# A change to a kernel

A Trainium2 kernel in Tile. Each change is traced through the code before it is run; then its result is given, and at the end why.

## The inputs

From the reference program:

~~~python
D_MODEL = 1024
BATCH = 1
SEQ = 256
DEPTH = 2
N_A = DEPTH // 2
N_B = DEPTH - N_A
D_FF = 2816
LRU_WIDTH = D_MODEL
LRU_BLOCKS = 4
LRU_BW = LRU_WIDTH // LRU_BLOCKS
CONV_W = 4
LRU_C = 8.0
N_HEADS = 16
HEAD_DIM = 64
D_ATTN = N_HEADS * HEAD_DIM
Q_BLOCK = 128
EPS = 1e-6
GRID_W = 64
CTX_LEN = 256
FOUR_GROUPS = 4
FOUR_GC = D_MODEL // 8
FOUR_WIDTH = FOUR_GROUPS * FOUR_GC
NA_HEADS = 8
NA_HEAD_DIM = D_MODEL // 16
NA_WIDTH = NA_HEADS * NA_HEAD_DIM
NA_WIN_ROWS = 8
NA_WIN_COLS = 16
POOL_SIZES = (2, 4, 8, 16)
POOL_GC = D_MODEL // len(POOL_SIZES)
MLP_HIDDEN = 4 * D_MODEL
N_MOD = 6
RMS_EPS = 1e-6
N_EVEN = (DEPTH + 1) // 2
N_ODD = DEPTH // 2
_drawn_inputs = setup_inputs
def setup_inputs(seed=0):
    out = dict(first_inputs(seed))
    for name, value in second_inputs(seed + 1).items():
        if name != "x":
            out[name + "_2"] = value
    return out
def setup_inputs(seed=0):
    import zlib
    import numpy as np
    out = dict(_drawn_inputs(seed))
    spreads = {}
    factors = {'ffn1_norm': 8.0,
     'mix_norm': 4.568,
     'a_b_r': 8.0,
     'a_b_i': 8.0,
     'kv_norm': 5.112,
     'k_norm': 8.0,
     'q_norm': 8.0,
     'ffn2_norm': 8.0,
     'norm1_g_2': 7.466,
     'norm2_g_2': 14.7,
     'q_norm_g_2': 24.853,
     'k_norm_g_2': 8.0,
     'rpb_2': 64.0,
     'pool_scale_2': 28.168}
    for name, (base, spread) in spreads.items():
        noise = np.random.default_rng([zlib.crc32(name.encode()), seed]).standard_normal(out[name].shape)
        drawn = base * np.exp(spread * noise) if base else spread * noise
        out[name] = __import__('jax').numpy.asarray(drawn.astype(out[name].dtype))
    for name, factor in factors.items():
        out[name] = (out[name] * factor).astype(out[name].dtype)
    return out
~~~

## The kernel

This version passes the check below. Parts that the changes do not touch are left out, as marked.

~~~python
from contextlib import ExitStack
import numpy as np
import concourse.bass as bass
import concourse.tile as tile
from concourse import mybir
F32 = mybir.dt.float32
F32R = mybir.dt.float32r
AF = mybir.ActivationFunctionType
ALU = mybir.AluOpType
AX = mybir.AxisListType
P = 128
S = 256
D = 1024
DFF = 2816
HID = 4096
EPS = 1e-6
BIG = 1e30
FLUSH_AT = 4
FLUSH_T = 6
TAIL = 1
AHEAD = 600
ACT, ACC = 38, 1
LS, LN = (2, 3), (2, 3)
PIN_E, PIN_M = -2, -2
PIECE = 1024
EVEN_LOAD, EVEN_PART = (6, 2), (9, 2)
STICK_LOAD, STICK_PART, STICK_Q = (8, 3), (13, 1), 2
def _chunks(n):
    out = []
    c = 0
    while c < n:
        w = min(512, n - c)
        out.append((c, w))
        c += w
    return out
def _groups(rows, w):
    kt, per = rows // P, 2048 // w
    return [(k, min(per, kt - k)) for k in range(0, kt, per)]
def _pack_tile(w, k0, nk, c0, wd):
    return w[k0 * P : (k0 + nk) * P, c0 : c0 + wd].reshape(nk, P, wd).transpose(1, 0, 2).reshape(P, nk * wd)
def _plan(rows, cols):
    off, plan = 0, []
    for c0, wd in _chunks(cols):
        parts = []
        for k0, nk in _groups(rows, wd):
            parts.append((k0, nk, off))
            off += P * nk * wd
        plan.append((c0, wd, parts))
    return plan, off
def _pack(w):
    plan, total = _plan(*w.shape)
    out = np.empty(total, w.dtype)
    for c0, wd, parts in plan:
        for k0, nk, off in parts:
            out[off : off + P * nk * wd] = _pack_tile(w, k0, nk, c0, wd).reshape(-1)
    return out
def _col(v):
    return np.asarray(v).reshape(-1, P).T
def _turned(x):
    return np.ascontiguousarray(x.T.reshape(4, 2, P, S).transpose(0, 2, 1, 3).reshape(4 * P, 2 * S))
_WEIGHTS = {}
# ... lines 62 to 75 left out
_VECS = {}
def _vec_table():
    names = []
    for l in range(2):
        names += [(f"ffn1_norm{l}", 8), (f"mix_norm{l}", 8), (f"ffn2_norm{l}", 8), (f"norm1{l}", 8), (f"norm2{l}", 8)]
        names += [(f"b_mod{l}", 48)]
    names += [("kv_norm", 8), ("conv_w", 32), ("conv_b", 8), ("b_r", 8), ("b_i", 8), ("lam", 8)]
    names += [("pool_scale", 8), ("k_norm", 1), ("q_norm", 1), ("k_norm2", 1), ("q_norm2", 1)]
    off = 0
    for n, w in names:
        _VECS[n] = (off, w)
        off += w
    return off
_NV = _vec_table()
def _layout(inputs):
# ... lines 91 to 101 left out
    def put(name, cols):
        o, w = _VECS[name]
        vec[:, o : o + w] = cols
# ... lines 105 to 118 left out
    for name, src in (("k_norm", "k_norm"), ("q_norm", "q_norm"), ("k_norm2", "k_norm_g_2"), ("q_norm2", "q_norm_g_2")):
        v = g[src].reshape(-1)
        put(name, np.concatenate([v, v]).reshape(P, 1))
    a["vec"] = vec
    for name, src in (("wr", "a_w_r"), ("wi", "a_w_i")):
        a[name] = np.ascontiguousarray(g[src][0].reshape(4, 2, P, 256).transpose(2, 0, 1, 3).reshape(P, 2048))
    a["wpool"] = np.ascontiguousarray(g["w_pool_2"][0].reshape(4, 2, P, 256).transpose(2, 0, 1, 3).reshape(P, 2048))
    rpb = g["rpb_2"][0]
    q = np.arange(64)
# ... lines 128 to 130 left out
    dc = np.clip(k[None, :] - q[:, None] + 15, 0, 30)
    bias = np.empty((2, 64, 8, 6, 64), np.float32)
    for rp in range(2):
        for s in range(6):
            bias[rp, :, :, s, :] = np.where(inside[:, None, :], rpb[:, 5 + s - rp, :][:, dc].transpose(1, 0, 2), -BIG)
    bias = bias.reshape(P, 2, 4, 384)
    a["rpb"] = np.concatenate([bias[:, :, :2], np.zeros((P, 2, 1, 384), np.float32), bias[:, :, 2:]], axis=2).reshape(P, 2 * 5 * 384)
    i = np.arange(P)
    ident = np.eye(P, dtype=np.float32)
    flip = ident[::-1]
    stick = np.zeros((P, 3, P), np.float32)
    hidden = np.where(i[:, None] + i[None, :] <= 127, -BIG, 0.0)
    stick[:, 0, :] = hidden
    stick[:, 2, :] = hidden
    n = np.arange(S)
    ang = 2.0 * np.pi * (np.outer(n, n) % S) / S
    fn = np.concatenate([np.cos(ang), np.sin(ang)], axis=1) / np.sqrt(S * P)
    fn = fn.reshape(2, P, 2 * S).transpose(1, 0, 2).reshape(P, 4 * S)
    angc = 2.0 * np.pi * (np.outer(i, i) % P) / P
    fc = np.concatenate([np.cos(angc), -np.sin(angc)], axis=1)
    pool = np.zeros((4, S, S))
    for gi, w in enumerate((2, 4, 8, 16)):
        lo, hi = np.clip(n - w // 2, 0, S), np.clip(n + w - w // 2, 0, S)
        for t in range(S):
            pool[gi, lo[t] : hi[t], t] = 1.0 / (hi[t] - lo[t])
            pool[gi, t, t] -= 1.0
    pool = pool.reshape(4, 2, P, S).transpose(2, 0, 1, 3).reshape(P, 8 * S)
    a["con"] = np.concatenate([ident, flip, stick.reshape(P, 3 * P)], axis=1).astype(np.float32)
    a["dft"] = np.concatenate([fn.astype(np.float32), g["w_four_2"][0].transpose(1, 0, 2).reshape(P, 512), fc.astype(np.float32)], axis=1)
    a["pool"] = pool.astype(np.float32)
    return a
def v2(t):
    return t.rearrange("p (b n) -> p b n", b=2)
class _Kernel:
    def __init__(self, ctx, tc, dram, out, stop=None):
        self.tc, self.nc, self.dram, self.out, self.stop = tc, tc.nc, dram, out, stop
        pool = lambda name, bufs, **k: ctx.enter_context(tc.tile_pool(name=name, bufs=bufs, **k))
        self.const = pool("const", 1)
        self.raw_p = pool("raw", 4)
        self.hi_p = pool("hi", 4)
# ... lines 171 to 173 left out
        self.junk_p = pool("junk", 1)
        self.sm_p = pool("sm", 6)
        self.ps = pool("ps", 6, space=bass.MemoryType.PSUM)
        self.pt = pool("pt", 2, space=bass.MemoryType.PSUM)
        self.background = []
        self.deferred = []
        self.marks = []
    def vec(self, name, k=0, n=None):
        o, w = _VECS[name]
        return self.vecs[:, o + k : o + (w if n is None else k + n)]
    def slot(self, name, dtype=F32, shape=(P, 512)):
        return self.act_p.tile(list(shape), dtype, tag="a", name=name)
    def pair(self):
        return self.slot("ah", F32R), self.slot("al", F32R)
    def behind(self, ins):
        return self.tc.issue_after(ins.ins)
    def ahead(self):
        return self.tc.high_priority(AHEAD)
    def next_chunk(self, name, i):
        return self.chunk(name, i, self.marks[-2:-1])
    def bank(self, name="mm"):
        return self.ps.tile([P, 512], F32, tag="mm", name=name)
    def tbank(self, name="tr"):
        return self.pt.tile([P, 512], F32, tag="tr", name=name)
    def split(self, src, hi, lo, engine=None):
        nc = self.nc
        nc.scalar.activation(out=hi, in_=src, func=AF.Copy)
        (engine or nc.vector).tensor_tensor(out=lo, in0=src, in1=hi.bitcast(F32), op=ALU.subtract)
    def raw(self, name, off, n):
        t = self.raw_p.tile([P, 2048], F32, tag="raw", name="raw")
        self.nc.sync.dma_start(t[:, :n], self.dram[name][off : off + P * n].rearrange("(p n) -> p n", p=P))
        return t
    def wsplit(self, t, n):
        hi = self.hi_p.tile([P, 2048], F32R, tag="hi", name="hi")
        lo = self.lo_p.tile([P, 2048], F32R, tag="lo", name="lo")
        for i in range(0, n, PIECE):
            sl = slice(i, min(n, i + PIECE))
            self.split(t[:, sl], hi[:, sl], lo[:, sl])
        return hi, lo
# ... lines 213 to 226 left out
    def chunk(self, name, i, pins=(), rider=None):
        _, rows, cols = _WEIGHTS[name][1:]
        plan, _ = _plan(rows, cols)
        _, wd, parts = plan[i]
        return wd, self.parts(name, parts, wd, pins, rider)
    def shifted_chunk(self, name, i, sh):
        acc = self.acc_p.tile([P, 512], F32, tag="acc", name="acc")
        def rider(k, w):
            with self.ahead():
                self.scaled_sum(acc, w, sh[:, k : k + 1], k == 0)
        return self.chunk(name, i, rider=rider), acc
    def scaled_sum(self, acc, w, s, first):
        if first:
            self.nc.vector.tensor_scalar(out=acc, in0=w, scalar1=s, scalar2=None, op0=ALU.mult)
        else:
            self.nc.vector.scalar_tensor_tensor(out=acc, in0=w, scalar=s, in1=acc, op0=ALU.mult, op1=ALU.add)
    def chunk_ff(self, name, part, c, pins=()):
        base = part * P * (D // P) * DFF
        c0, wd = _chunks(DFF)[c]
        parts = [(k0, nk, base + P * (D // P) * c0 + P * k0 * wd) for k0, nk in _groups(D, wd)]
        return wd, self.parts(name, parts, wd, pins)
    def mm_token(self, ps, a, t, w, first, last):
        nc = self.nc
        k, wh, wl = w
        ah, al = a[k // 2]
        o = (k % 2) * S + t * P
        ah, al = ah[:, o : o + P], al[:, o : o + P]
        nc.tensor.matmul(ps, lhsT=ah, rhs=wh, start=first, stop=False)
        nc.tensor.matmul(ps, lhsT=ah, rhs=wl, start=False, stop=False)
        nc.tensor.matmul(ps, lhsT=al, rhs=wh, start=False, stop=last)
    def mm_turned(self, ps, a, b, w, first, last):
        nc = self.nc
        k, wh, wl = w
        ah, al = a[k // 2]
        o = (k % 2) * S
        ah, al = ah[:, o : o + S], al[:, o : o + S]
        wh, wl = wh[:, b * P : (b + 1) * P], wl[:, b * P : (b + 1) * P]
        ps = ps[:, (b % 2) * S : (b % 2 + 1) * S]
        mm = lambda lhsT, rhs, start, stop: nc.tensor.matmul(ps, lhsT=lhsT, rhs=rhs, start=start, stop=stop, skip_group_check=True)
        mm(wh, ah, first, False)
        mm(wh, al, False, False)
        mm(wl, ah, False, last)
    def defer(self, fn):
        self.deferred.append(fn)
    def flush(self, n=None):
        todo, self.deferred = self.deferred[:n], self.deferred[len(self.deferred[:n]):]
        for fn in todo:
            fn()
    def stages(self, n, *fns, fill=None):
        fill = fill or {}
        for i in range(n + max(lag for _, lag in fns)):
            if i:
                self.flush()
            for fn, lag in reversed(fns):
                if 0 <= i - lag < n:
                    fn(i - lag)
            for fn in fill.get(i, ()):
                fn()
    def unit(self, a, t, chunk, name="mm"):
        wd, ws = chunk
        ps = self.bank(name)
        n = len(self.deferred)
        for i, w in enumerate(ws):
            if i == min(FLUSH_AT, len(ws) - 1):
                self.flush(n)
            self.mm_token(ps[:, :wd], a, t, w, i == 0, i == len(ws) - 1)
        return ps
    def lead_units(self, a, chunk, name="mm"):
        wd, ws = chunk
        ps = [self.bank(name), self.bank(name)]
        for k2 in range(len(ws) // 2):
            if k2 >= 2:
                self.flush()
            for t in range(2):
                for w in ws[2 * k2 : 2 * k2 + 2]:
                    self.mm_token(ps[t][:, :wd], a, t, w, w[0] == 0, w[0] == len(ws) - 1)
        return ps
    def turned(self, a, chunk, done, name="mm", lead=False):
        wd, ws = chunk
        nb = wd // S
# ... lines 307 to 327 left out
    def transpose4(self, src, n=4):
        ps = self.tbank()
        for j in range(n):
            self.nc.tensor.transpose(ps[:, j * P : (j + 1) * P], src[:, j * P : (j + 1) * P], self.ident)
        return ps
    def split_tr(self, src, dst, half, t):
        ps = self.transpose4(src)
        for j in range(2):
            if t == 0:
                dst[2 * half + j] = self.pair()
            tr = ps[:, j * S : (j + 1) * S].rearrange("p (b n) -> p b n", b=2)
            hi, lo = (v2(z)[:, :, t * P : (t + 1) * P] for z in dst[2 * half + j])
            self.split(tr, hi, lo)
    def squares(self, k2, src):
        sq = self.slot("sq")
        self.nc.scalar.activation(out=sq, in_=src, func=AF.Square)
        if k2 == 0:
            self.acc_sq = sq
        else:
            self.nc.gpsimd.tensor_tensor(out=self.acc_sq, in0=self.acc_sq, in1=sq, op=ALU.add)
    def fold(self, sq):
        self.nc.gpsimd.tensor_tensor(out=sq[:, 0:S], in0=sq[:, 0:S], in1=sq[:, S : 2 * S], op=ALU.add)
        return sq[:, 0:S]
    def rstd(self, parts, tag="rs"):
        nc = self.nc
        ps = self.tbank()
# ... lines 354 to 358 left out
        ms = self.sm_p.tile([P, 2], F32, tag="ms", name="ms")
        rs = self.sm_p.tile([P, 2], F32, tag=tag, name="rs")
# ... lines 361 to 366 left out
    def spread(self, diag):
        ps = self.tbank()
        self.nc.tensor.matmul(ps[:, 0:S], lhsT=self.ones, rhs=diag[:, 0:S], start=True, stop=True)
        return ps[:, 0:S]
    def later_norm(self, parts, want, done):
        def one():
            with self.ahead():
                rs, diag = self.rstd(parts)
            if not want:
                done(rs, None)
                return
            def two():
                r = self.slot("R")
                with self.ahead():
                    self.nc.scalar.activation(out=r[:, 0:S], in_=self.spread(diag), func=AF.Copy)
                    done(rs, r[:, 0:S])
            self.defer(two)
        self.defer(one)
    def gained(self, src, k2, gain, turn=False):
        nc = self.nc
        hi, lo = self.pair()
        for b in range(2):
            g = gain[:, 2 * k2 + b : 2 * k2 + b + 1]
            sl = slice(b * S, (b + 1) * S)
            s = src[:, sl][:, ::-1] if turn else src[:, sl]
            nc.scalar.activation(out=hi[:, sl], in_=s, func=AF.Copy, scale=g)
            nc.vector.scalar_tensor_tensor(
                out=lo[:, sl], in0=s, scalar=g, in1=hi[:, sl].bitcast(F32), op0=ALU.mult, op1=ALU.subtract
            )
        return hi, lo
    def set_norm(self, rs, r):
        self.rs, self.R = rs, r
    def prep(self, gain, k2, xT, want=True):
        xT[k2] = self.gained(self.x[k2], k2, self.vec(gain))
        self.squares(k2, self.x[k2])
        if k2 == 3:
            self.later_norm([self.fold(self.acc_sq)], want, self.set_norm)
    def load(self):
        nc = self.nc
        con = self.const.tile([P, 5 * P], F32, name="con")
        self.x = [self.const.tile([P, 512], F32, name=f"x{k}") for k in range(4)]
        self.vecs = self.const.tile([P, _NV], F32, name="vecs")
        nc.scalar.dma_start(self.vecs, self.dram["vec"])
        for k in range(4):
            nc.sync.dma_start(self.x[k], self.dram["x"][k * P : (k + 1) * P])
        nc.scalar.dma_start(con, self.dram["con"])
        self.mhalf = self.const.tile([P, 16], F32, name="mhalf")
        nc.gpsimd.memset(self.mhalf, -0.5)
        self.ones = self.const.tile([P, P], F32, name="ones")
        nc.gpsimd.memset(self.ones, 1.0)
        self.ident = con[:, 0:P]
        self.flip = con[:, P : 2 * P]
        self.stick_mask = con[:, 2 * P : 5 * P].rearrange("p (b n) -> p b n", b=3)
    def tick(self):
        if self.background:
            self.background.pop(0)()
    def residual(self, k2, ps, scale):
        nc = self.nc
        x = self.x[k2]
        if isinstance(scale, float):
            nc.vector.scalar_tensor_tensor(out=x, in0=ps, scalar=scale, in1=x, op0=ALU.mult, op1=ALU.add)
            return
        for b in range(2):
            sl = slice(b * S, (b + 1) * S)
            nc.vector.scalar_tensor_tensor(
                out=x[:, sl], in0=ps[:, sl], scalar=scale[:, 2 * k2 + b : 2 * k2 + b + 1], in1=x[:, sl], op0=ALU.mult, op1=ALU.add
            )
    def by_token(self, out, ps, op=ALU.mult):
        self.nc.vector.tensor_tensor(out=v2(out), in0=v2(ps), in1=self.R.unsqueeze(1).to_broadcast([P, 2, S]), op=op)
    def ffn(self, a_name, b_name, xT, after, before=None, inject=None, first=False):
        nc = self.nc
        nch = len(_chunks(DFF))
        hT, s_ = [None] * (DFF // S), {}
        def gate_done(c, j, ps):
            s = s_[j] = self.slot("s")
            self.by_token(s, ps)
            nc.scalar.activation(out=s, in_=s, func=AF.Silu)
            nc.gpsimd.tensor_tensor(out=v2(s), in0=v2(s), in1=self.R.unsqueeze(1).to_broadcast([P, 2, S]), op=ALU.mult)
        def up_done(c, j, ps):
            s = s_.pop(j)
            nc.vector.tensor_tensor(out=s, in0=ps, in1=s, op=ALU.mult)
            hi, lo = hT[2 * c + j] = self.pair()
            self.split(s, hi, lo)
# ... lines 450 to 463 left out
        self.gemm2(b_name, hT, 0.5, after)
    def gemm2(self, name, aT, scale, after):
        _, rows, cols = _WEIGHTS[name][1:]
        plan, _ = _plan(rows, cols)
        np_ = len(plan[0][2])
        marks = self.marks[-2:]
        lead = np_ - min(TAIL, np_)
        order = [(i, j) for i in range(lead) for j in range(2)] + [(i, j) for j in range(2) for i in range(lead, np_)]
        step = 0
        for h in range(2):
            _, wd, parts = plan[h]
            banks, tiles = [None, None], {}
            for i, j in order:
# ... lines 477 to 488 left out
                if i == np_ - 1:
                    self.residual(2 * h + j, banks[j], scale)
                    after(2 * h + j)
    def gemm2_parts(self, name, aT, scale, after):
        _, rows, cols = _WEIGHTS[name][1:]
        plan, _ = _plan(rows, cols)
        tiles = {}
        def load(h, i, pins=()):
            _, wd, parts = plan[h]
            tiles[h, i] = self.parts(name, parts[i : i + 1], wd, pins)
        def part(h, i, j):
            n = len(self.deferred)
            ps = self.bank("o")
            if (h, i) not in tiles:
                load(h, i)
            ws = tiles[h, i]
            for b in range(2):
                for w in ws:
                    self.mm_turned(ps, aT, 2 * j + b, w, w is ws[0], w is ws[-1])
            self.flush(n)
            self.residual(2 * h + j, ps, scale)
            if i == len(plan[h][2]) - 1:
                after(2 * h + j)
        return load, part
    def decay_rate(self):
        nc = self.nc
        t = lambda n: self.const.tile([P, 8], F32, name=n)
        lam = self.vec("lam")
        neg, ab, q, den, z, z2, acc = (t(f"lam{i}") for i in range(7))
        self.rate4, self.rate8 = t("rate4"), t("rate8")
        nc.gpsimd.tensor_scalar(out=neg, in0=lam, scalar1=-1.0, scalar2=None, op0=ALU.mult)
        nc.vector.tensor_tensor(out=ab, in0=neg, in1=lam, op=ALU.max)
        nc.scalar.activation(out=q, in_=ab, func=AF.Sigmoid, scale=-1.0)
        nc.gpsimd.tensor_scalar(out=den, in0=q, scalar1=-1.0, scalar2=2.0, op0=ALU.mult, op1=ALU.add)
        nc.vector.reciprocal(out=den, in_=den)
        nc.gpsimd.tensor_tensor(out=z, in0=q, in1=den, op=ALU.mult)
        nc.gpsimd.tensor_tensor(out=z2, in0=z, in1=z, op=ALU.mult)
        nc.gpsimd.memset(acc, 2.0 / 19)
        for n in range(8, -1, -1):
            nc.gpsimd.tensor_tensor(out=acc, in0=acc, in1=z2, op=ALU.mult)
            nc.gpsimd.tensor_scalar(out=acc, in0=acc, scalar1=2.0 / (2 * n + 1), scalar2=None, op0=ALU.add)
        nc.gpsimd.tensor_tensor(out=acc, in0=acc, in1=z, op=ALU.mult)
        nc.gpsimd.tensor_scalar(out=neg, in0=neg, scalar1=0.0, scalar2=None, op0=ALU.max)
        nc.gpsimd.tensor_tensor(out=acc, in0=acc, in1=neg, op=ALU.add)
        nc.gpsimd.tensor_scalar(out=self.rate4, in0=acc, scalar1=4.0, scalar2=None, op0=ALU.mult)
        nc.gpsimd.tensor_scalar(out=self.rate8, in0=acc, scalar1=-8.0, scalar2=None, op0=ALU.mult)
    def const_raw(self, name, n, width):
        per = 2048 // width
        out = []
        for i in range(0, n, per):
            m = min(per, n - i)
            t = self.raw_p.tile([P, 2048], F32, tag="raw", name=name)
            self.nc.sync.dma_start(t[:, : m * width], self.dram[name][:, i * width : (i + m) * width])
            out += [t[:, j * width : (j + 1) * width] for j in range(m)]
        return out
    def rglru(self, xT, after):
# ... lines 545 to 567 left out
        def gate_done(c, j, ps):
            self.by_token(gT[2 * c + j], ps)
# ... lines 570 to 612 left out
        def gated():
            self.flush()
            with self.behind(i3):
                for b in range(4):
                    nc.scalar.activation(out=gT[b], in_=gT[b], func=AF.Gelu_apprx_tanh)
            for b in range(4):
                y = self.slot("y")
                nc.gpsimd.tensor_tensor(out=y, in0=gT[b], in1=rec[b], op=ALU.mult)
                aT[b] = self.pair()
                self.split(y, *aT[b])
        self.context_gemm(gated)
        self.gemm2("wout", aT, 1.0, after)
    def head_scale(self, ps, rs, r):
        nc = self.nc
        sq = self.slot("sq")
        mark = nc.scalar.activation(out=sq, in_=ps, func=AF.Square, scale=1.0 if rs is None else rs)
        nc.vector.tensor_reduce(out=r, in_=sq.rearrange("p (h d) -> p h d", h=8), axis=AX.X, op=ALU.add)
        nc.gpsimd.tensor_scalar(out=r, in0=r, scalar1=1.0 / 64, scalar2=EPS, op0=ALU.mult, op1=ALU.add)
        nc.gpsimd.tensor_tensor(out=r, in0=r, in1=self.mhalf[:, 0:8], op=ALU.pow)
        if rs is not None:
            nc.gpsimd.tensor_scalar(out=r, in0=r, scalar1=rs, scalar2=None, op0=ALU.mult)
        return mark
    def heads_out(self, n, gain, dst, t, soon=False):
        def later():
            tr = self.transpose4(n)
            for j in range(2):
                self.nc.scalar.activation(
                    out=dst[j].rearrange("p (c n) -> p c n", c=2)[:, :, t * P : (t + 1) * P],
                    in_=tr[:, j * 256 : (j + 1) * 256].rearrange("p (c n) -> p c n", c=2), func=AF.Copy, scale=gain,
                )
        if soon:
            self.defer(later)
        else:
            self.defer(lambda: self.defer(later))
    def head_norm(self, ps, rs, gain, dst, t):
        r = self.sm_p.tile([P, 8], F32, tag="hr", name="hr")
        mark = self.head_scale(ps, rs, r)
        n = self.slot("n")
        self.nc.vector.tensor_tensor(
            out=n.rearrange("p (h d) -> p h d", h=8), in0=ps.rearrange("p (h d) -> p h d", h=8),
            in1=r.unsqueeze(2).to_broadcast([P, 8, 64]), op=ALU.mult,
        )
        self.heads_out(n, gain, dst, t)
        return mark
    def head_raw(self, ps, rs, gain, dst, t, r):
        n = self.slot("n")
        self.nc.scalar.activation(out=n, in_=ps, func=AF.Copy)
        self.heads_out(n, gain, dst, t, True)
        return self.head_scale(ps, rs, r)
    def kv_prep(self):
        self.kv_aT = [self.gained(self.x[k2], k2, self.vec("kv_norm"), True) for k2 in range(4)]
        rs = self.rs
        def turn():
            ps = self.tbank()
            self.nc.tensor.matmul(ps[:, 0:2], lhsT=self.flip, rhs=rs, start=True, stop=True)
            self.kv_rs = self.sm_p.tile([P, 2], F32, tag="rsr", name="rsr", bufs=1)
            self.nc.vector.tensor_copy(out=self.kv_rs, in_=ps[:, 0:2])
        self.defer(turn)
    def kv_gemm(self):
# ... lines 672 to 674 left out
        for c in range(4):
            ch = self.chunk("kv", c)
            for r in range(2):
                rs = self.kv_rs[:, 1 - r : 2 - r]
                ps = self.unit(self.kv_aT, r, ch)
                if c < 2:
                    self.head_norm(ps, rs, self.vec("k_norm"), self.kT[2 * c : 2 * c + 2], r)
                else:
                    nc.scalar.activation(out=self.v[r][c - 2], in_=ps, func=AF.Copy, scale=rs)
    def stick(self, xT, after):
        nc = self.nc
        qT = [self.slot("qT") for _ in range(4)]
        qr, pin = {}, [None, None]
        def q_done(c, t, ps):
            qr[c, t] = self.sm_p.tile([P, 8], F32, tag=f"qr{c}{t}", name="qr", bufs=1)
            self.marks.append(self.head_raw(ps, self.rs[:, t : t + 1], self.qgain, qT[2 * c : 2 * c + 2], t, qr[c, t]))
        for t, ps in enumerate(self.lead_units(xT, self.chunk("wq", 0))):
            q_done(0, t, ps)
        wq = self.chunk("wq", 1)
        q_unit = lambda t: q_done(1, t, self.unit(xT, t, wq))
        q_unit(0)
        aT = [None] * 4
        o, zm, p_, wt = {}, {}, {}, {}
        flat = lambda a: a.rearrange("p b n -> p (b n)")
        def scores(h):
            pair, base = h // 2, 64 * (h % 2)
            rows = slice(base, base + 64)
            q = qT[pair // 2][rows, (pair % 2) * S : (pair % 2 + 1) * S]
            k = self.kT[pair // 2][rows, (pair % 2) * S : (pair % 2 + 1) * S]
            z = self.bank("z")
            nc.tensor.matmul(z[:, 0:256], lhsT=q[:, P:S], rhs=k, start=True, stop=True)
            nc.tensor.matmul(z[:, 256:384], lhsT=q[:, 0:P], rhs=k[:, P:S], start=True, stop=True)
            zm = self.zm[h % len(self.zm)]
            for t, b0, b1 in ((1, 0, 2), (0, 2, 3)):
                pin[0] = nc.vector.scalar_tensor_tensor(
                    out=zm[:, b0:b1, 1:129], in0=z[:, b0 * P : b1 * P].rearrange("p (b n) -> p b n", b=b1 - b0),
                    scalar=qr[h // 8, t][:, h % 8 : h % 8 + 1], in1=self.stick_mask[:, b0:b1], op0=ALU.mult, op1=ALU.add,
                )
            p, sg = self.slot("p", F32, (P, 3, 129)), self.slot("sg", F32, (P, 3, P))
            nc.scalar.activation(out=p, in_=zm, func=AF.Sigmoid, scale=-1.0)
            pin[1] = nc.scalar.activation(out=sg, in_=zm[:, :, 1:129], func=AF.Sigmoid)
            nc.vector.tensor_tensor_scan(
                out=flat(p), data0=flat(p), data1=flat(self.first_one), initial=0.0, op0=ALU.mult, op1=ALU.add
            )
            nc.gpsimd.tensor_tensor(out=sg, in0=sg, in1=p[:, :, 0:128], op=ALU.mult)
            p_[h] = flat(sg)
        def turn(h):
            tr = self.transpose4(p_.pop(h), 3)
            wt[h] = self.slot("wT", F32, (P, 384))
            if h % 2:
                nc.scalar.activation(out=wt[h], in_=tr[:, 0:384], func=AF.Copy)
            else:
                nc.vector.tensor_copy(out=wt[h], in_=tr[:, 0:384])
        def weigh(h):
            half, hh = divmod(h, 8)
            if hh == 0:
                o[half] = [self.bank("o"), self.bank("o")]
            wT = wt.pop(h)
            v = [self.v[r][half][:, hh * 64 : (hh + 1) * 64] for r in range(2)]
            od = [o[half][t][:, hh * 64 : (hh + 1) * 64] for t in range(2)]
            nc.tensor.matmul(od[1], lhsT=wT[:, 0:P], rhs=v[0], start=True, stop=False)
            nc.tensor.matmul(od[1], lhsT=wT[:, P : 2 * P], rhs=v[1], start=False, stop=True)
            nc.tensor.matmul(od[0], lhsT=wT[:, 2 * P : 3 * P], rhs=v[1], start=True, stop=True)
            if hh == 7:
                for t in range(2):
                    s = self.slot("s")
                    nc.scalar.activation(out=s, in_=o[half][t], func=AF.Copy)
                    self.defer(lambda t=t, s=s: self.split_tr(s, aT, half, t))
        load, part = self.gemm2_parts("wo", aT, 1.0, after)
        fill = {STICK_Q: [lambda: q_unit(1)]}
        for n in range(2):
            fill.setdefault(STICK_LOAD[0] + STICK_LOAD[1] * n, []).append(lambda n=n: load(n, 0, list(pin)))
            for j in range(2):
                fill.setdefault(STICK_PART[0] + STICK_PART[1] * (2 * n + j), []).append(lambda n=n, j=j: part(n, 0, j))
        self.stages(16, (scores, 0), (turn, LS[0]), (weigh, LS[1]), fill=fill)
        self.flush()
        for h in range(2):
            for j in range(2):
                part(h, 1, j)
    def mod_pieces(self, l):
        nc = self.nc
        pieces = []
        def piece(n):
            w = self.raw(f"mod{l}", n * P * 2 * D, 2 * D)
            for s, cols in [(self.silu_c, self.mod[l])] + ([(self.silu_x, self.modx)] if l == 0 and n < 8 else []):
                for b in range(2):
                    junk = self.junk_p.tile([P, D], F32, tag="junk", name="junk")
                    nc.vector.tensor_tensor_reduce(
                        out=junk, in0=w[:, b * D : (b + 1) * D], in1=s, scale=1.0, scalar=0.0, op0=ALU.mult, op1=ALU.add,
                        accum_out=cols[:, 2 * n + b : 2 * n + b + 1],
                    )
        for n in range(24):
            pieces.append(lambda n=n: piece(n))
            if l == 0 and n == 7:
                pieces += [lambda: (self.ctx_gain(), self.context_prep()), self.context_turn]
        pieces.append(lambda: self.mod_done(l))
        return pieces
    def ctx_gain(self):
        self.nc.gpsimd.tensor_tensor(out=self.modx, in0=self.modx, in1=self.vec("b_mod0", 0, 16), op=ALU.add)
        self.nc.gpsimd.tensor_scalar(out=self.Gx, in0=self.modx[:, 8:16], scalar1=1.0, scalar2=None, op0=ALU.add)
        self.nc.gpsimd.tensor_tensor(out=self.Gx, in0=self.Gx, in1=self.vec("norm10"), op=ALU.mult)
    def mod_done(self, l):
        nc = self.nc
        m = self.mod[l]
        nc.gpsimd.tensor_tensor(out=m, in0=m, in1=self.vec(f"b_mod{l}"), op=ALU.add)
        for i in range(2):
            g = self.G[l][i]
            nc.gpsimd.tensor_scalar(out=g, in0=m[:, 24 * i + 8 : 24 * i + 16], scalar1=1.0, scalar2=None, op0=ALU.add)
            nc.gpsimd.tensor_tensor(out=g, in0=g, in1=self.vec(f"norm{i + 1}{l}"), op=ALU.mult)
        if l:
            nc.gpsimd.tensor_tensor(out=m[:, 16:24], in0=m[:, 16:24], in1=self.vec("pool_scale"), op=ALU.mult)
    def modulated(self, n, k2, G, sh):
        nc = self.nc
        hi, lo = self.pair()
        v = self.slot("v")
        for b in range(2):
            sl, k = slice(b * S, (b + 1) * S), slice(2 * k2 + b, 2 * k2 + b + 1)
            self.last = nc.scalar.activation(out=hi[:, sl], in_=n[:, sl], func=AF.Identity, scale=G[:, k], bias=sh[:, k])
            nc.vector.tensor_scalar(out=v[:, sl], in0=n[:, sl], scalar1=G[:, k], scalar2=sh[:, k], op0=ALU.mult, op1=ALU.add)
        nc.vector.tensor_tensor(out=lo, in0=v, in1=hi.bitcast(F32), op=ALU.subtract)
        return hi, lo
    def prep_mod(self, l, which, k2, ops):
# ... lines 797 to 805 left out
        nc.scalar.activation(out=sq, in_=self.x[3], func=AF.Square)
        def done(rs, r):
            self.set_norm(rs, r)
            for k in range(4):
                n = self.slot("n")
                nc.gpsimd.tensor_tensor(out=v2(n), in0=v2(self.x[k]), in1=r.unsqueeze(1).to_broadcast([P, 2, S]), op=ALU.mult)
                ops[1][k] = self.modulated(n, k, G, sh)
                self.marks.append(self.last)
        self.later_norm([self.sq3, sq[:, 0:S], sq[:, S : 2 * S]], True, done)
    def mlp(self, l, ops, after):
# ... lines 816 to 818 left out
        def done(c, j, ps):
            r = self.slot("r")
            nc.scalar.activation(out=r, in_=ps, func=AF.Relu)
            nc.vector.tensor_tensor(out=r, in0=ps, in1=r, op=ALU.mult)
            hT[2 * c + j] = self.pair()
            self.split(r, *hT[2 * c + j])
        def first_done(j, ps):
            s, r = self.slot("s"), self.slot("r")
            self.by_token(s, ps)
            for b in range(2):
                sl, col = slice(b * S, (b + 1) * S), shw[:, 2 * j + b : 2 * j + b + 1]
                nc.scalar.activation(out=r[:, sl], in_=s[:, sl], func=AF.Relu, bias=col)
                nc.vector.scalar_tensor_tensor(out=r[:, sl], in0=s[:, sl], scalar=col, in1=r[:, sl], op0=ALU.add, op1=ALU.mult)
            hT[j] = self.pair()
            self.split(r, *hT[j])
        ch, acc = self.shifted_chunk(a, 0, self.mod[l][:, 24:32])
        shw = self.sm_p.tile([P, 4], F32, tag="shw", name="shw", bufs=1)
# ... lines 836 to 850 left out
    def context_prep(self):
        nc = self.nc
        src = [self.slot("ctx") for _ in range(4)]
        for k in range(4):
            nc.sync.dma_start(src[k], self.dram["ctx"][k * P : (k + 1) * P])
            self.squares(k, src[k])
        self.ctx_n = src
        def done(rs, r):
            for n in src:
                nc.gpsimd.tensor_tensor(out=v2(n), in0=v2(n), in1=r.unsqueeze(1).to_broadcast([P, 2, S]), op=ALU.mult)
        self.later_norm([self.fold(self.acc_sq)], True, done)
    def context_turn(self):
        self.ctx_aT = [self.modulated(n, k, self.Gx, self.modx[:, 0:8]) for k, n in enumerate(self.ctx_n)]
# ... lines 864 to 878 left out
    def even(self, ops, after):
        nc = self.nc
        f = [None, None]
        qT = [self.slot("q2") for _ in range(2)]
        kT = [self.slot("k2") for _ in range(2)]
        v = [self.slot("v2") for _ in range(2)]
        def evac(c, t, ps):
            if c == 0:
                nc.scalar.activation(out=f[t], in_=ps, func=AF.Copy)
            elif c == 1:
                self.head_norm(ps, None, self.qgain2, qT, t)
            elif c == 2:
                self.head_norm(ps, None, self.vec("k_norm2"), kT, t)
            else:
                nc.scalar.activation(out=v[t], in_=ps, func=AF.Copy)
        ch, acc = self.shifted_chunk("wie", 1, self.mod[0][:, 0:8])
        shw = self.slot("shw")
        def shift():
            ps = self.tbank()
            nc.tensor.matmul(ps, lhsT=self.ones, rhs=acc, start=True, stop=True)
            nc.scalar.activation(out=shw, in_=ps, func=AF.Copy)
        self.defer(shift)
        for t, ps in enumerate(self.lead_units(ops[0], ch)):
# ... lines 902 to 906 left out
        for t, ps in enumerate(self.lead_units(xT, ch)):
# ... lines 908 to 914 left out
        fn = [four[:, 0:512], four[:, 512:1024]]
        wf, fc = four[:, 1024:1536], four[:, 1536:1792]
        aT = [None] * 4
        o, l, pp, pt, pin = [None, None], [None, None], {}, {}, [None, None]
        def scores(i):
            t, h = divmod(i, 8)
            if h == 0:
                l[t] = self.sm_p.tile([P, 8], F32, tag=f"l{t}", name="l", bufs=1)
            pair, base = h // 2, 64 * (h % 2)
            rows, cols = slice(base, base + 64), slice((pair % 2) * S, (pair % 2 + 1) * S)
            q = qT[pair // 2][rows, cols][:, t * P : (t + 1) * P]
            sc = self.bank("sc")
            ks = (kT, self.kx) if h % 4 < 2 else (self.kx, kT)
            for n, kk in enumerate(ks):
                nc.tensor.matmul(sc[:, n * S : (n + 1) * S], lhsT=q, rhs=kk[pair // 2][rows, cols], start=True, stop=True)
            b0, b1 = ((0, 2), (1, 2), (2, 3), (2, 4))[h % 4]
            off = 0 if t else 128
            bz = bias[h // 4].rearrange("p (b n) -> p b n", b=5)[:, b0 : b1 + 1 : b1 - b0, off : off + 256]
            s, p = self.slot("s"), self.slot("p")
            m = self.sm_p.tile([P, 1], F32, tag="m", name="m")
            pin[0] = nc.vector.tensor_tensor_reduce(
                out=s.rearrange("p (b n) -> p b n", b=2), in0=sc.rearrange("p (b n) -> p b n", b=2), in1=bz, scale=-1.0, scalar=BIG,
                op0=ALU.add, op1=ALU.min, accum_out=m,
            )
            pin[1] = nc.scalar.activation(out=p, in_=s, func=AF.Exp, bias=m, scale=-1.0, accum_out=l[t][:, h : h + 1])
            pp[i] = p
        def turn(i):
            tr = self.transpose4(pp.pop(i))
            pt[i] = self.slot("pT")
            nc.scalar.activation(out=pt[i], in_=tr, func=AF.Copy)
# ... lines 945 to 963 left out
        def f_unit(t):
            if t == 0:
                f_unit.w = self.chunk("wie", 0)
            f[t] = self.slot("f")
            evac(0, t, self.unit(xT, t, f_unit.w))
        def four_w():
            for i in range(2):
                ps = self.bank("cw")
                nc.tensor.matmul(ps, lhsT=fc[:, i * P : (i + 1) * P], rhs=wf, start=True, stop=True)
                t = self.slot("cw")
                nc.scalar.activation(out=t, in_=ps, func=AF.Copy)
                cw.append(t)
# ... lines 976 to 984 left out
            def later():
                for i in range(2):
                    nc.tensor.matmul(
                        of[g2][:, gg * S : (gg + 1) * S], lhsT=cw[i][:, gr * P : (gr + 1) * P], rhs=a[:, i * S : (i + 1) * S], start=i == 0, stop=i == 1
                    )
                if gg == 0:
                    return
                aT[g2] = self.pair()
                self.split(of[g2], *aT[g2])
            self.defer(later)
        load, part = self.gemm2_parts("woe", aT, self.mod[0][:, 16:24], after)
        f_unit(0)
        fill = {0: [lambda: f_unit(1)], 1: [four_w]}
# ... lines 998 to 1021 left out
    def odd(self, u, after):
# ... lines 1023 to 1027 left out
        for i in range(2):
            acc = self.acc_p.tile([P, 512], F32, tag="acc", name="acc")
# ... lines 1030 to 1046 left out
        for gi in range(4):
            z = self.slot("z")
            for t in range(2):
# ... lines 1050 to 1053 left out
                )
            zs.append(z)
        for gi in range(4):
            ps = self.bank("o")
            for b in range(2):
                for t in range(2):
                    nc.tensor.matmul(
                        ps[:, b * S : (b + 1) * S], lhsT=zs[gi][:, t * 256 + b * P : t * 256 + (b + 1) * P],
                        rhs=pm[gi][:, t * S : (t + 1) * S], start=t == 0, stop=t == 1,
# ... lines 1063 to 1065 left out
    def setup(self):
        nc = self.nc
        tl = lambda n, w: self.const.tile([P, w], F32, name=n)
        self.mod, self.modx = [tl("mod0", 48), tl("mod1", 48)], tl("modx", 16)
        self.G = [[tl(f"G{l}{i}", 8) for i in range(2)] for l in range(2)]
        self.Gx = tl("Gx", 8)
        self.qgain, self.qgain2 = tl("qgain", 1), tl("qgain2", 1)
        nc.gpsimd.tensor_scalar(out=self.qgain, in0=self.vec("q_norm"), scalar1=0.125, scalar2=None, op0=ALU.mult)
        nc.gpsimd.tensor_scalar(out=self.qgain2, in0=self.vec("q_norm2"), scalar1=0.125, scalar2=None, op0=ALU.mult)
        c = self.const.tile([P, 2 * D], F32, name="c")
        nc.sync.dma_start(c, self.dram["c"].partition_broadcast(P))
        nc.scalar.activation(out=c, in_=c, func=AF.Silu)
        self.silu_c, self.silu_x = c[:, 0:D], c[:, D : 2 * D]
        self.decay_rate()
        self.first_one = self.const.tile([P, 3, 129], F32, name="first")
        nc.gpsimd.memset(self.first_one, 0.0)
        nc.gpsimd.memset(self.first_one[:, 0:3:2, 0:1], 1.0)
        self.zm = []
        for i in range(3):
            z = self.const.tile([P, 3, 129], F32, name=f"zm{i}")
            nc.gpsimd.memset(z[:, 0:3:2, 0:1], BIG)
            nc.gpsimd.memset(z[:, 1:2, 0:1], -BIG)
            self.zm.append(z)
    def run(self):
        stop = self.stop
        new = lambda: [None] * 4
        self.load()
        a = new()
        for k in range(4):
            self.prep("ffn1_norm0", k, a)
        self.setup()
        self.background = self.mod_pieces(0) + self.mod_pieces(1)
        first = [
            ("ffn1_0", lambda xT, after: self.ffn("f1a0", "f1b0", xT, after, first=True), "mix_norm0", True),
            ("mix_0", lambda xT, after: self.rglru(xT, after), "ffn2_norm0", True),
            ("ffn2_0", lambda xT, after: self.ffn("f2a0", "f2b0", xT, after), "ffn1_norm1", True),
            ("ffn1_1", lambda xT, after: self.ffn("f1a1", "f1b1", xT, after, self.kv_prep, self.kv_gemm), "mix_norm1", False),
            ("mix_1", lambda xT, after: self.stick(xT, after), "ffn2_norm1", True),
            ("ffn2_1", lambda xT, after: self.ffn("f2a1", "f2b1", xT, after), None, None),
        ]
        two = lambda: (new(), new())
        for name, phase, gain, want in first:
            b = new() if gain is not None else two()
            if name == stop:
                phase(a, self.emit)
                return
            if gain is not None:
                phase(a, lambda k2: self.prep(gain, k2, b, want))
            else:
                phase(a, lambda k2: self.prep_mod(0, 0, k2, b))
            a = b
        b = two()
        self.even(a, self.emit if stop == "m0" else lambda k2: self.prep_mod(0, 1, k2, b))
        if stop == "m0":
            return
        a, b = b, new()
        self.mlp(0, a, self.emit if stop == "out0" else lambda k2: self.odd_prep(k2, b))
        if stop == "out0":
            return
        a, b = b, two()
        self.odd(a, self.emit if stop == "m1" else lambda k2: self.prep_mod(1, 1, k2, b))
        if stop == "m1":
            return
        self.mlp(1, b, self.emit)
    def emit(self, k2):
        self.nc.sync.dma_start(self.out[k2 * P : (k2 + 1) * P], self.x[k2])
def _build(arrays, stop=None):
    import concourse.bacc as bacc
    nc = bacc.Bacc("TRN2", target_bir_lowering=False, num_devices=1)
    dram = {n: nc.dram_tensor(f"in_{n}_dram", a.shape, mybir.dt.from_np(a.dtype), kind="ExternalInput").ap() for n, a in arrays.items()}
    out = nc.dram_tensor("out_0_dram", (4 * P, 2 * S), F32, kind="ExternalOutput").ap()
    with tile.TileContext(nc, schedule_with_timeline_sim=True) as tc, ExitStack() as ctx:
        _Kernel(ctx, tc, dram, out, stop).run()
    return nc
def kernel(**inputs):
    from concourse.bass_utils import run_bass_kernel_spmd
    arrays = _layout(inputs)
    nc = _build(arrays)
    r = run_bass_kernel_spmd(nc, [{f"in_{n}_dram": a for n, a in arrays.items()}], core_ids=[0])
    return r.results[0]["out_0_dram"].reshape(4, P, 2, S).transpose(3, 0, 2, 1).reshape(1, S, D)
~~~

## The check

Each version is built for the chip and then run in the instruction-level simulator with its race detector on. The run must end, and the outputs must be finite and agree with the reference within bounds. A version can fail by a data race, a semaphore race, a deadlock, NaN or inf, wrong values, a read of memory that it has not written, or a refusal by the build. The simulator fills memory that was never written with NaN and refuses most reads of bytes that still belong to an earlier tile. Tile gives a tile its slot at its first write; tiles of one tag take their slots in the order in which the code first writes them, while other ready work may be reordered; a deadlock over slots is found when the kernel is built.

## Change 1, to the kernel above

~~~diff
--- before.py
+++ after.py
@@ -24,7 +24,8 @@
 PIN_E, PIN_M = -2, -2
 PIECE = 1024
 EVEN_LOAD, EVEN_PART = (6, 2), (9, 2)
-STICK_LOAD, STICK_PART, STICK_Q = (8, 3), (13, 1), 2
+STICK_LOAD, STICK_PART, STICK_Q = (8, 11), (13, 14, 15, 16), (None, 2)
+SOON = True
 def _chunks(n):
     out = []
     c = 0
@@ -138,10 +139,7 @@
     i = np.arange(P)
     ident = np.eye(P, dtype=np.float32)
     flip = ident[::-1]
-    stick = np.zeros((P, 3, P), np.float32)
     hidden = np.where(i[:, None] + i[None, :] <= 127, -BIG, 0.0)
-    stick[:, 0, :] = hidden
-    stick[:, 2, :] = hidden
     n = np.arange(S)
     ang = 2.0 * np.pi * (np.outer(n, n) % S) / S
     fn = np.concatenate([np.cos(ang), np.sin(ang)], axis=1) / np.sqrt(S * P)
@@ -155,7 +153,7 @@
             pool[gi, lo[t] : hi[t], t] = 1.0 / (hi[t] - lo[t])
             pool[gi, t, t] -= 1.0
     pool = pool.reshape(4, 2, P, S).transpose(2, 0, 1, 3).reshape(P, 8 * S)
-    a["con"] = np.concatenate([ident, flip, stick.reshape(P, 3 * P)], axis=1).astype(np.float32)
+    a["con"] = np.concatenate([ident, flip, hidden], axis=1).astype(np.float32)
     a["dft"] = np.concatenate([fn.astype(np.float32), g["w_four_2"][0].transpose(1, 0, 2).reshape(P, 512), fc.astype(np.float32)], axis=1)
     a["pool"] = pool.astype(np.float32)
     return a
@@ -403,7 +401,7 @@
             self.later_norm([self.fold(self.acc_sq)], want, self.set_norm)
     def load(self):
         nc = self.nc
-        con = self.const.tile([P, 5 * P], F32, name="con")
+        con = self.const.tile([P, 3 * P], F32, name="con")
         self.x = [self.const.tile([P, 512], F32, name=f"x{k}") for k in range(4)]
         self.vecs = self.const.tile([P, _NV], F32, name="vecs")
         nc.scalar.dma_start(self.vecs, self.dram["vec"])
@@ -416,7 +414,7 @@
         nc.gpsimd.memset(self.ones, 1.0)
         self.ident = con[:, 0:P]
         self.flip = con[:, P : 2 * P]
-        self.stick_mask = con[:, 2 * P : 5 * P].rearrange("p (b n) -> p b n", b=3)
+        self.hidden = con[:, 2 * P : 3 * P]
     def tick(self):
         if self.background:
             self.background.pop(0)()
@@ -644,7 +642,7 @@
             self.defer(later)
         else:
             self.defer(lambda: self.defer(later))
-    def head_norm(self, ps, rs, gain, dst, t):
+    def head_norm(self, ps, rs, gain, dst, t, soon=False):
         r = self.sm_p.tile([P, 8], F32, tag="hr", name="hr")
         mark = self.head_scale(ps, rs, r)
         n = self.slot("n")
@@ -652,13 +650,8 @@
             out=n.rearrange("p (h d) -> p h d", h=8), in0=ps.rearrange("p (h d) -> p h d", h=8),
             in1=r.unsqueeze(2).to_broadcast([P, 8, 64]), op=ALU.mult,
         )
-        self.heads_out(n, gain, dst, t)
+        self.heads_out(n, gain, dst, t, soon)
         return mark
-    def head_raw(self, ps, rs, gain, dst, t, r):
-        n = self.slot("n")
-        self.nc.scalar.activation(out=n, in_=ps, func=AF.Copy)
-        self.heads_out(n, gain, dst, t, True)
-        return self.head_scale(ps, rs, r)
     def kv_prep(self):
         self.kv_aT = [self.gained(self.x[k2], k2, self.vec("kv_norm"), True) for k2 in range(4)]
         rs = self.rs
@@ -684,17 +677,15 @@
     def stick(self, xT, after):
         nc = self.nc
         qT = [self.slot("qT") for _ in range(4)]
-        qr, pin = {}, [None, None]
+        pin = [None, None]
         def q_done(c, t, ps):
-            qr[c, t] = self.sm_p.tile([P, 8], F32, tag=f"qr{c}{t}", name="qr", bufs=1)
-            self.marks.append(self.head_raw(ps, self.rs[:, t : t + 1], self.qgain, qT[2 * c : 2 * c + 2], t, qr[c, t]))
+            self.marks.append(self.head_norm(ps, self.rs[:, t : t + 1], self.qgain, qT[2 * c : 2 * c + 2], t, SOON))
         for t, ps in enumerate(self.lead_units(xT, self.chunk("wq", 0))):
             q_done(0, t, ps)
         wq = self.chunk("wq", 1)
         q_unit = lambda t: q_done(1, t, self.unit(xT, t, wq))
-        q_unit(0)
         aT = [None] * 4
-        o, zm, p_, wt = {}, {}, {}, {}
+        o, p_, wt = {}, {}, {}
         flat = lambda a: a.rearrange("p b n -> p (b n)")
         def scores(h):
             pair, base = h // 2, 64 * (h % 2)
@@ -702,21 +693,17 @@
             q = qT[pair // 2][rows, (pair % 2) * S : (pair % 2 + 1) * S]
             k = self.kT[pair // 2][rows, (pair % 2) * S : (pair % 2 + 1) * S]
             z = self.bank("z")
-            nc.tensor.matmul(z[:, 0:256], lhsT=q[:, P:S], rhs=k, start=True, stop=True)
-            nc.tensor.matmul(z[:, 256:384], lhsT=q[:, 0:P], rhs=k[:, P:S], start=True, stop=True)
-            zm = self.zm[h % len(self.zm)]
-            for t, b0, b1 in ((1, 0, 2), (0, 2, 3)):
-                pin[0] = nc.vector.scalar_tensor_tensor(
-                    out=zm[:, b0:b1, 1:129], in0=z[:, b0 * P : b1 * P].rearrange("p (b n) -> p b n", b=b1 - b0),
-                    scalar=qr[h // 8, t][:, h % 8 : h % 8 + 1], in1=self.stick_mask[:, b0:b1], op0=ALU.mult, op1=ALU.add,
-                )
-            p, sg = self.slot("p", F32, (P, 3, 129)), self.slot("sg", F32, (P, 3, P))
-            nc.scalar.activation(out=p, in_=zm, func=AF.Sigmoid, scale=-1.0)
-            pin[1] = nc.scalar.activation(out=sg, in_=zm[:, :, 1:129], func=AF.Sigmoid)
-            nc.vector.tensor_tensor_scan(
-                out=flat(p), data0=flat(p), data1=flat(self.first_one), initial=0.0, op0=ALU.mult, op1=ALU.add
+            nc.tensor.matmul(z[:, 0:S], lhsT=self.mask[:, 0:P], rhs=self.mask[:, P : 3 * P], start=True, stop=False, skip_group_check=True)
+            nc.tensor.matmul(z[:, 0:P], lhsT=q[:, 0:P], rhs=k[:, P:S], start=False, stop=False, skip_group_check=True)
+            nc.tensor.matmul(z[:, P : 3 * P], lhsT=q[:, P:S], rhs=k, start=False, stop=True, skip_group_check=True)
+            p, st, sg = self.stay[h % len(self.stay)], self.slot("st", F32, (P, 3, 129)), self.slot("sg", F32, (P, 3, P))
+            z3 = z[:, 0:384].rearrange("p (b n) -> p b n", b=3)
+            nc.scalar.activation(out=p[:, :, 1:129], in_=z3, func=AF.Sigmoid, scale=-1.0)
+            pin[1] = nc.scalar.activation(out=sg, in_=z3, func=AF.Sigmoid)
+            pin[0] = nc.vector.tensor_tensor_scan(
+                out=flat(st), data0=flat(p), data1=flat(self.fresh), initial=0.0, op0=ALU.mult, op1=ALU.add
             )
-            nc.gpsimd.tensor_tensor(out=sg, in0=sg, in1=p[:, :, 0:128], op=ALU.mult)
+            nc.gpsimd.tensor_tensor(out=sg, in0=sg, in1=st[:, :, 0:128], op=ALU.mult)
             p_[h] = flat(sg)
         def turn(h):
             tr = self.transpose4(p_.pop(h), 3)
@@ -732,20 +719,26 @@
             wT = wt.pop(h)
             v = [self.v[r][half][:, hh * 64 : (hh + 1) * 64] for r in range(2)]
             od = [o[half][t][:, hh * 64 : (hh + 1) * 64] for t in range(2)]
-            nc.tensor.matmul(od[1], lhsT=wT[:, 0:P], rhs=v[0], start=True, stop=False)
-            nc.tensor.matmul(od[1], lhsT=wT[:, P : 2 * P], rhs=v[1], start=False, stop=True)
-            nc.tensor.matmul(od[0], lhsT=wT[:, 2 * P : 3 * P], rhs=v[1], start=True, stop=True)
+            nc.tensor.matmul(od[0], lhsT=wT[:, 0:P], rhs=v[1], start=True, stop=True)
+            nc.tensor.matmul(od[1], lhsT=wT[:, P : 2 * P], rhs=v[0], start=True, stop=False)
+            nc.tensor.matmul(od[1], lhsT=wT[:, 2 * P : 3 * P], rhs=v[1], start=False, stop=True)
             if hh == 7:
                 for t in range(2):
                     s = self.slot("s")
                     nc.scalar.activation(out=s, in_=o[half][t], func=AF.Copy)
                     self.defer(lambda t=t, s=s: self.split_tr(s, aT, half, t))
         load, part = self.gemm2_parts("wo", aT, 1.0, after)
-        fill = {STICK_Q: [lambda: q_unit(1)]}
+        fill = {}
+        at = lambda step, fn: fill.setdefault(step, []).append(fn)
+        for t, step in enumerate(STICK_Q):
+            if step is None:
+                q_unit(t)
+            else:
+                at(step, lambda t=t: q_unit(t))
         for n in range(2):
-            fill.setdefault(STICK_LOAD[0] + STICK_LOAD[1] * n, []).append(lambda n=n: load(n, 0, list(pin)))
+            at(STICK_LOAD[n], lambda n=n: load(n, 0, list(pin)))
             for j in range(2):
-                fill.setdefault(STICK_PART[0] + STICK_PART[1] * (2 * n + j), []).append(lambda n=n, j=j: part(n, 0, j))
+                at(STICK_PART[2 * n + j], lambda n=n, j=j: part(n, 0, j))
         self.stages(16, (scores, 0), (turn, LS[0]), (weigh, LS[1]), fill=fill)
         self.flush()
         for h in range(2):
@@ -1077,15 +1070,19 @@
         nc.scalar.activation(out=c, in_=c, func=AF.Silu)
         self.silu_c, self.silu_x = c[:, 0:D], c[:, D : 2 * D]
         self.decay_rate()
-        self.first_one = self.const.tile([P, 3, 129], F32, name="first")
-        nc.gpsimd.memset(self.first_one, 0.0)
-        nc.gpsimd.memset(self.first_one[:, 0:3:2, 0:1], 1.0)
-        self.zm = []
+        self.fresh = self.const.tile([P, 3, 129], F32, name="fresh")
+        nc.gpsimd.memset(self.fresh, 0.0)
+        nc.gpsimd.memset(self.fresh[:, 0:2, 0:1], 1.0)
+        self.stay = []
         for i in range(3):
-            z = self.const.tile([P, 3, 129], F32, name=f"zm{i}")
-            nc.gpsimd.memset(z[:, 0:3:2, 0:1], BIG)
-            nc.gpsimd.memset(z[:, 1:2, 0:1], -BIG)
-            self.zm.append(z)
+            p = self.const.tile([P, 3, 129], F32, name=f"stay{i}")
+            nc.gpsimd.memset(p[:, 0:2, 0:1], 0.0)
+            nc.gpsimd.memset(p[:, 2:3, 0:1], 1.0)
+            self.stay.append(p)
+        self.mask = self.const.tile([P, 3 * P], F32R, name="mask")
+        nc.scalar.activation(out=self.mask[:, 0:P], in_=self.ident, func=AF.Copy)
+        for i in (1, 2):
+            nc.scalar.activation(out=self.mask[:, i * P : (i + 1) * P], in_=self.hidden, func=AF.Copy)
     def run(self):
         stop = self.stop
         new = lambda: [None] * 4
~~~

### Trace

1. The diff, hunk by hunk.
- Constants: `STICK_LOAD=(8,11)`, `STICK_PART=(13,14,15,16)`, `STICK_Q=(None,2)`, `SOON=True`.
- `_layout`: `con` becomes ident, flip, `hidden`, 384 columns.
- `load`: `con` is `[P, 3*P]`, `self.hidden = con[:, 256:384]`.
- `head_norm` gains `soon`; `head_raw` goes.
- `q_done` calls `head_norm`; the `qr` tags go; tag "hr" is used.
- `scores`: three matmuls into bank `z` (mask, then two score blocks without `start`); ScalarE reads `z` directly; the scan writes a new slot `st` from const tile `stay[h%3]`.
- `weigh`: block order changes.
- `fill` is rebuilt.
- `setup`: `fresh`, `stay0..2`, and the F32R `mask` `[P,384]` written by ScalarE copies.

Partly left out: `__init__` (bufs of `act_p`), `parts`, `kv_gemm`, `ffn`, `rstd`; nothing is assumed of them.

2. Schedule. Old loads: 8+3n = 8, 11. Old parts: 13+(2n+j) = 13, 14, 15, 16. Old `q_unit(0)` ran before `stages`, `q_unit(1)` at step 2. The new tables give the same steps. `stages` runs i = 0..18, so every step is reached.

3. Is `qT` written before `scores` reads it? `heads_out(..., soon=True)` does `self.defer(later)`, one flush deep. `q_done(0,0)` and `q_done(0,1)` defer two; `q_unit(0)` calls `unit`, with `n = len(self.deferred)` and `self.flush(n)` at i = 4, so `qT[0:2]` is written before `scores(0)`. `q_done(1,0)` is flushed at i = 1, `q_done(1,1)` (fill at 2) at i = 3. `scores(8)` is the first to read `qT[2]`. `self.rs` is read at the same point as before, after the flushes in `lead_units`.

4. Query scale. Before: `zm = z*qr + mask`, with `qr` per token and head. Now `n = ps * r` comes before the transpose and `qgain` after it. Both give q·r·gain·k. `r` from `head_scale` includes `rs` in both. Tag "hr" has 6 slots and each `r` is consumed inside `head_norm`.

5. Mask contents. `con` is loaded in `load`; `setup` runs later and copies `ident` to columns 0:128 and `hidden` to 128:256 and 256:384, all on ScalarE to an F32R output, as `split` writes `hi`. All 384 columns have a writer. `lhsT=mask[:,0:128]` (identity), `rhs=mask[:,128:384]` gives `z[:,0:256] = [hidden, hidden]`. Products are 0, 1·0 or 1·(-1e30), and 0·(-1e30) is zero, so all are finite. Both operands are F32R in SBUF; the output is 256 fp32 in one bank.

6. Which blocks need the mask? New layout:
- Block 0 (`z[:,0:128]`) is q tokens 0:128 against `k[:,P:S]`; this was old block 2, masked.
- Block 1 (`z[:,128:256]`) is q tokens 128:256 against `k[:,0:128]`; this was old block 0, masked.
- Block 2 (`z[:,256:384]`) is q tokens 128:256 against `k[:,128:256]`; this was old block 1, unmasked.

The mask covers blocks 0 and 1, as required.

7. Written-bits in `z`. Matmul 1 has `start=True`, M = 128. The Trainium skill, PSUM — Partial Sum Buffer, states that such a matmul clears the bits of the whole 2 KiB bank on the quadrants it writes, sets them on its own columns, and that a later matmul without the flag adds where the bit is set and overwrites where it is clear, element by element.
- After matmul 1: columns 0:256 are set, 256:512 are clear, on all four quadrants.
- Matmul 2 (`z[:,0:P]`, M = 128) adds onto the mask.
- Matmul 3 (`z[:,P:3P]`) adds on 128:256 and overwrites on 256:384.

Does stale data or NaN in 256:384 enter the sum? The bits there are clear, so the value is replaced. The same page warns that a second first-flag in the bank clears an open group; none comes, and `z` is a full bank of its own. `skip_group_check=True` is on all three, covering the differing regions.

8. Order and row tiles. Matmul 1 has K = 128; matmuls 2 and 3 have K = 64 at `base` 0 (h = 0) or 64 (h = 1, h = 15). The Trainium skill, TensorE: Matmul & The Clock Gate, states that matmuls start and end in program order, so the clear precedes both adds. Could two row tiles write the bank together? Matmuls 2 and 3 use the same `rows`, hence one row tile. Matmul 1 occupies all 128 rows, including those the next two need. The measured collision is between different row tiles of one tiling mode; a full-array matmul and a 64-row one are not that pair. This stays a residual risk in the builder's or detector's handling. Consecutive heads get different `self.bank("z")` tiles.

9. Readers of `z`. Two ScalarE sigmoids read columns 0:384, all written. VectorE no longer touches the bank, so no two engines read it together. Masked entries: z ≈ -1e30, so `p = sigmoid(1e30) = 1` and `sg = 0`, the same arguments that `zm` gave before.

10. Scan. State = `data0*state + data1` over 387 columns.
- Block 0, column 0: `p = 0`, `fresh = 1`, so the state is 1.
- Block 1, column 0: the same reset.
- Block 2, column 0: `p = 1`, `fresh = 0`, so block 1's product carries on.

This matches the old reset for old blocks 0 and 2 and the old carry for old block 1. `sg * st[:,:,0:128]` takes the exclusive product. The scan writes all 387 columns of `st`, so the pad columns of `stay` are never overwritten and remain valid for h = 3, 6, … 15. Columns 1:129 are written by the sigmoid before each scan. Reuse of `stay[0]` at h = 3 is a write after the scan's read of one tile, which Tile orders. The two `fresh` memsets overlap on one tile, also tracked.

11. `weigh`. `wT[:,0:P]` (block 0, tokens 0:128, keys half 1) goes with `v[1]` into `od[0]`. `wT[:,P:2P]` (keys half 0) goes with `v[0]` and `wT[:,2P:3P]` with `v[1]` into `od[1]`. `od[0]` and `od[1]` are separate banks, and the `od[1]` group opens and closes within one head.

12. Space and slots. Per partition: `con` shrinks by 1024 bytes, `mask` adds 1536, the four `qr` tags go; `fresh` and `stay` match the old sizes. Net growth is about 0.4 KiB; the total cannot be formed. Tag "a": `scores` takes two slots (`st`, `sg`) as before; `head_norm` takes `sq` then `n`, the same count. Tag "mm": 6 banks, allocation sequence unchanged, with `z` now held until the second sigmoid; the sigmoids depend only on `z`, `stay` and an "a" slot. `pin[0]` is still a VectorE instruction and `pin[1]` a ScalarE one, both set before step 8.

13. Weighing. No fault follows from the printed lines. The riskiest new access is matmul 3 over `z[:,P:3P]` without `start`, half adding and half overwriting; it is closed by `start=True` on the 128-partition mask matmul, which clears the whole bank. Lesser risks are a builder refusal over mixed F32R and F32 matmuls or row groups in one accumulation, and the small SBUF growth. The forecast is a pass.

Verdict before the run: it passes the check (chance of passing: 72 in 100).

### Result

The version passed the check.

## Why change 1 passed

A near version read memory that it had not written, or went out of bounds:

~~~text
RuntimeError: Attempt to read data for sbuf tensor qT_8107 (id: 818) accessed memory that's potentially conflicting with
  - al_7221 (line 183, 
~~~

From that version to this one:

~~~diff
--- before.py
+++ after.py
@@ -26,5 +26,5 @@
 EVEN_LOAD, EVEN_PART = (6, 2), (9, 2)
 STICK_LOAD, STICK_PART, STICK_Q = (8, 11), (13, 14, 15, 16), (None, 2)
-SOON = False
+SOON = True
 def _chunks(n):
     out = []
~~~

The fragile place is the first read of `qT` in `scores`. The rule comes from the code: `stages` flushes only under `if i:`, so `scores(0)` is traced after exactly one flush that covers `q_done(0,0)` and `q_done(0,1)`, the `self.flush(n)` inside `unit` called by `q_unit(0)`. With `SOON = True`, `heads_out` does `self.defer(later)`, and that flush traces the transposes and the ScalarE copies into `qT[0:2]`, both token halves, before the score matmuls. The passing kernel had the same protection through `self.heads_out(n, gain, dst, t, True)` in the removed `head_raw`.

With `SOON = False` the branch is `self.defer(lambda: self.defer(later))`. The flush in `unit` only queues `later` again, and the copies are traced at i = 1, after `scores(0)` has read `qT[0]`. Tile orders a read only behind writes traced before it, so that read has no writer. The message fits: a read of `qT_8107` meets bytes that conflict with `al_7221`, an earlier tile of tag "a". It does not name the reading instruction; in the printed code only the score matmuls read `qT`, and only those of `scores(0)` are traced before their writer. On a chip such a read would take stale bytes (not run).

The second risk, `z[:, P : 3 * P]` without `start`, is closed by `start=True` on the mask matmul, which by the Trainium skill, PSUM — Partial Sum Buffer, clears the written-bits of the whole bank.

The trace in hindsight. Step 3 decided it: one `defer`, flushed in `unit` at i = 4, before `scores(0)`. Step 13 ranked the unflagged matmul riskiest, whereas the near version failed on this deferral depth. Step 1's "nothing is assumed of them" is false, since step 3 leans on left-out code; no other claim is false. Step 3's "i = 4" and "after the flushes in `lead_units`" rest on the chunk length from the left-out `parts`. The run settles that the build accepts the F32R mask matmul with F32 score matmuls in one bank, and that the SBUF growth fits. Step 8's row-tile doubt is settled for the build and the race detector only; on the chip it is not run.

To carry over. When a change moves a tile's writer onto a helper that defers its work, count the flushes traced between the `defer` and the first reader, including a loop that skips its flush on the first trip, and compare that count with the depth of the deferral.
